# A change to a kernel

A Trainium2 kernel in Tile. Each change is traced through the code before it is run; then its result is given, and at the end why.

## The inputs

From the reference program:

~~~python
D_MODEL = 1024
BATCH = 1
SEQ = 1024
DEPTH = 1
GRID_W = 64
CTX_LEN = 256
EPS = 1e-6
N_MOD = 6
D_RNN = 1024
RG_BLOCKS = 8
RG_BLOCK = D_RNN // RG_BLOCKS
CONV_W = 4
CONV_PAD_L = 2
RG_C = 8.0
MLA_HEADS = 8
QK_NOPE = 64
QK_ROPE = 32
V_HEAD = 64
Q_LORA = 256
KV_LORA = 128
ROPE_BASE = 10000.0
ATTN_SCALE = (QK_NOPE + QK_ROPE) ** -0.5
Q_BLOCK = 128
N_BRANCH = 2
N_EXPERTS = 16
CAPACITY_FACTOR = 2
D_EXPERT = 1024
SPLIT_POINTS = (D_RNN, 2 * D_RNN, 2 * D_RNN + Q_LORA, 2 * D_RNN + Q_LORA + KV_LORA, 2 * D_RNN + Q_LORA + KV_LORA + QK_ROPE)
D_IN = 2 * D_RNN + Q_LORA + KV_LORA + QK_ROPE + N_BRANCH * D_MODEL
kernel_name = "hybrid_rglru_mla_ecmoe_diffusion_layer"
~~~

The reference program's inputs, by name, type and shape:

~~~text
x: float32 [1, 1024, 1024]
c: float32 [1, 1024]
ctx: float32 [1, 256, 1024]
c_ctx: float32 [1024]
w_ada: float32 [1, 1024, 6144]
b_ada: float32 [1, 6144]
g_norm1: float32 [1, 1024]
g_norm2: float32 [1, 1024]
w_in: float32 [1, 1024, 4512]
conv_w: float32 [1, 4, 1024]
conv_b: float32 [1, 1024]
rg_wa: float32 [1, 2, 8, 128, 128]
rg_ba: float32 [1, 2, 1024]
rg_wx: float32 [1, 2, 8, 128, 128]
rg_bx: float32 [1, 2, 1024]
rg_lambda: float32 [1, 2, 1024]
w_rnn_out: float32 [1, 1024, 1024]
g_q_lora: float32 [1, 256]
w_uq: float32 [1, 256, 768]
g_kv_lora: float32 [1, 128]
w_uk: float32 [1, 128, 512]
w_uv: float32 [1, 128, 512]
g_q_nope: float32 [1, 64]
g_q_rope: float32 [1, 32]
g_k_nope: float32 [1, 64]
g_k_rope: float32 [1, 32]
w_mla_out: float32 [1, 512, 1024]
w_o: float32 [1, 1024, 1024]
w_router: float32 [1, 1024, 16]
w_e_gate: float32 [1, 16, 1024, 1024]
w_e_up: float32 [1, 16, 1024, 1024]
w_e_down: float32 [1, 16, 1024, 1024]
~~~

## The kernel

This version passes the check below. Parts that the changes do not touch are left out, as marked.

~~~python
from contextlib import ExitStack
import concourse.bass as bass
import concourse.tile as tile
from concourse import mybir
from concourse._compat import with_exitstack
import concourse._compat as _compat
def _warn_once_fixed(msg, *args, **kwargs):
    kwargs.pop("level", None)
    pass
_compat.warn_once_per_call_stack = _warn_once_fixed
_compat.log.warn_once_per_call_stack = _warn_once_fixed
try:
    import concourse.bass as _b
    _b.log.warn_once_per_call_stack = _warn_once_fixed
except Exception:
    pass
F32 = mybir.dt.float32
F32R = mybir.dt.float32r
I32 = mybir.dt.int32
U32 = mybir.dt.uint32
AF = mybir.ActivationFunctionType
OP = mybir.AluOpType
AX = mybir.AxisListType
P = 128
D = 1024
KD = D // P
SEQ = 1024
NT = SEQ // P
CTX = 256
NCT = CTX // P
TOK = CTX + SEQ
NKT = TOK // P
EPS = 1e-6
HEADS = 8
NOPE = 64
ROPE = 32
HR = ROPE // 2
QD = NOPE + ROPE
KA = QD + 1
VH = 64
QL = 256
KVL = 128
Z2 = QL + KVL + ROPE
SCALE = QD ** -0.5
NE = 16
CAP = 128
C_QKV = 2 * D
C_ZG = 2 * D + Z2
NEG = -3.0e38
@with_exitstack
def layer_kernel(ctx: ExitStack, tc: tile.TileContext, I, rope_tab, out, dbg=None):
    nc = tc.nc
    PSUM = bass.MemoryType.PSUM
    DRAM = bass.MemoryType.DRAM
    def pool(name, **kw):
        return tc.tile_pool(name=name, bufs=1, reuse_waits="tile", **kw)
    x, w_in, w_ada = I["x"][0], I["w_in"][0], I["w_ada"][0]
    consts = ctx.enter_context(tc.tile_pool(name="consts", bufs=1))
    wst = ctx.enter_context(tc.tile_pool(name="wst", bufs=1))
    dram = ctx.enter_context(tc.tile_pool(name="scratch", bufs=1, space=DRAM))
    ps = {}
    def open_psum(name):
        if ps:
            ps["g"].__exit__(None, None, None)
        ps["g"] = pool(name, space=PSUM)
        ps["p"] = ps["g"].__enter__()
    open_psum("ps1")
    def pa(name="pa"):
        return ps["p"].tile([P, 1024], F32, name=name, tag="a", bufs=3)
    def pb(name="pb"):
        return ps["p"].tile([P, 512], F32, name=name, tag="b", bufs=2)
    def split(h, l, src):
        nc.scalar.copy(h, src)
        nc.vector.tensor_tensor(l, src, h.bitcast(F32), OP.subtract)
    def mm3(o, lh, ll, rh, rl, start, stop):
        nc.tensor.matmul(o, lh, rh, start=start, stop=False)
        nc.tensor.matmul(o, lh, rl, start=False, stop=False)
        nc.tensor.matmul(o, ll, rh, start=False, stop=stop)
    def wsplit(src, shape, rt="wr", ht="wh", lt="wl", rb=4, hb=3, lb=3, pl=None, rpl=None):
        pl = pl or wst
        raw = (rpl or pl).tile([P] + shape, F32, name=rt, tag=rt, bufs=rb)
        nc.sync.dma_start(raw, src)
        h = pl.tile([P] + shape, F32R, name=ht, tag=ht, bufs=hb)
        l = pl.tile([P] + shape, F32R, name=lt, tag=lt, bufs=lb)
        split(h, l, raw)
        return h, l
    def krows(w, c0, n):
        return w[:, c0:c0 + n].rearrange("(k p) n -> p k n", p=P)
    def bcast(ap, n):
        return bass.AP(tensor=ap.tensor, offset=ap.offset, ap=[[0, P], [1, n]])
    q_d = dram.tile([HEADS, P, NT, KA], F32, name="q_d")
    k_d = dram.tile([HEADS, P, NKT, KA], F32, name="k_d")
    v_d = dram.tile([HEADS, P, NKT, VH], F32, name="v_d")
    ge_d = dram.tile([KD, P, SEQ], F32, name="ge_d")
    s0_d = dram.tile([KD, P, SEQ], F32, name="s0_d")
    s1_d = dram.tile([KD, P, SEQ], F32, name="s1_d")
    rn_d = dram.tile([KD, P, SEQ], F32, name="rn_d")
    h2_d = dram.tile([SEQ, D], F32, name="h2_d")
    mod_d = dram.tile([4, D], F32, name="mod_d")
    p1c = pool("p1")
    p1 = p1c.__enter__()
    jp = p1.tile([P, P], I32, name="jp")
    nc.gpsimd.iota(jp, pattern=[[1, P]], base=0, channel_multiplier=-1)
    ident = consts.tile([P, P], F32, name="ident")
    nc.vector.tensor_scalar(ident, jp, 0.0, None, op0=OP.is_equal)
    ones = consts.tile([P, 1], F32, name="ones")
    nc.vector.memset(ones, 1.0)
    eps = consts.tile([P, 2], F32, name="eps")
    nc.vector.memset(eps[:, 0:1], EPS)
    nc.vector.memset(eps[:, 1:2], -0.5)
    def rsqrt(ap, shape):
        h = eps[:, 1:2].to_broadcast(shape) if len(shape) == 2 else eps[:, 1:2, None].to_broadcast(shape)
        nc.gpsimd.tensor_tensor(ap, ap, h, OP.pow)
    invn = consts.tile([P, 22], F32, name="invn")
# ... lines 115 to 117 left out
    invq = consts.tile([P, 2, HEADS], F32, name="invq")
    nc.vector.memset(invq[:, 0], 1.0 / (NOPE * SCALE * SCALE))
    nc.vector.memset(invq[:, 1], 1.0 / (ROPE * SCALE * SCALE))
    crow = p1.tile([16, P], F32, name="crow")
# ... lines 122 to 124 left out
    for _ in range(14):
# ... lines 126 to 128 left out
    sc = consts.tile([P, KD, 2], F32, name="sc")
    nc.scalar.activation(sc.rearrange("p k w -> p w k"), cp[:, 0:16].rearrange("p (w k) -> p w k", w=2), AF.Silu)
    xnp = tc.tile_pool(name="xnp", bufs=1, side="right")
    xn_pool = xnp.__enter__()
    xh = xn_pool.tile([P, KD, TOK], F32R, name="xh")
    xl = xn_pool.tile([P, KD, TOK], F32R, name="xl")
    groups = [(1, [(x, i) for i in range(0, 4)], CTX), (1, [(x, i) for i in range(4, 8)], CTX + 512),
              (0, [(I["ctx"][0], i) for i in range(NCT)], 0)]
    XT, SS = {}, {}
    def load_x(g):
        ss = p1.tile([P, 8], F32, name="ss", bufs=3)
        SS[g] = ss
        XT[g] = []
        for j, (src, i) in enumerate(groups[g][1]):
            xt = p1.tile([P, D], F32, name="xt", bufs=10)
            nc.sync.dma_start(xt, src[i * P:(i + 1) * P, :])
            XT[g].append(xt)
    def stat_x(g):
        ss, n = SS[g], len(XT[g])
        for j, xt in enumerate(XT[g]):
            junk = pa("junk")
            nc.scalar.activation(junk, xt, AF.Square, accum_out=ss[:, j:j + 1])
        nc.vector.tensor_scalar(ss[:, :n], ss[:, :n], 1.0 / D, EPS, op0=OP.mult, op1=OP.add)
        rsqrt(ss[:, :n], [P, n])
        for j, xt in enumerate(XT[g]):
            nc.vector.tensor_scalar(xt, xt, ss[:, j:j + 1], None, op0=OP.mult)
    modp = [pa("modp") for _ in range(2)]
    WA = []
    for k in range(KD):
        wa = p1.tile([P, 2 * D], F32, name="wa", bufs=3)
        nc.sync.dma_start(wa, w_ada[k * P:(k + 1) * P, 0:2 * D])
        WA.append(wa)
        if k == 4:
            load_x(0)
            stat_x(0)
        for m in range(2):
            for n in range(2):
                nc.tensor.matmul(modp[m][0:2, n * 512:(n + 1) * 512], sc[:, k, :],
                                 wa[:, m * D + n * 512:m * D + (n + 1) * 512], start=(k == 0), stop=(k == KD - 1))
    rows = p1.tile([120, P], F32, name="rows")
    r0 = 0
    RO = {}
    for nm, ap, n in (("g1", I["g_norm1"].rearrange("o (k p) -> (o k) p", p=P), 8),
# ... lines 172 to 175 left out
                      ("bx", I["rg_bx"].rearrange("o d (k p) -> (o d k) p", p=P), 16),
                      ("lam", I["rg_lambda"].rearrange("o d (k p) -> (o d k) p", p=P), 16),
                      ("g2", I["g_norm2"].rearrange("o (k p) -> (o k) p", p=P), 8)):
        nc.sync.dma_start(rows[r0:r0 + n, :], ap)
# ... lines 180 to 183 left out
    colv = consts.tile([P, 120], F32, name="colv")
    nc.vector.tensor_copy(colv, colp[:, :120])
    def col(nm, j, n=1):
        return colv[:, RO[nm] + j:RO[nm] + j + n]
    mo = consts.tile([P, 16, 2], F32, name="mo")
    mrow = p1.tile([2, 2, D], F32, name="mrow")
# ... lines 190 to 193 left out
    for m in range(2):
        for k in range(KD):
            nc.tensor.transpose(modv[:, m * KD + k, :], mrow[:, m, k * P:(k + 1) * P], ident[0:2, 0:2])
    nc.vector.tensor_tensor(mo, modv, col("bada", 0, 16)[:, :, None].to_broadcast([P, 16, 2]), OP.add)
    A1 = consts.tile([P, KD, 2], F32, name="A1")
    nc.vector.scalar_tensor_tensor(A1, mo[:, 8:16, :], 1.0,
                                   col("g1", 0, 8)[:, :, None].to_broadcast([P, 8, 2]),
                                   op0=OP.add, op1=OP.mult)
    B1 = mo[:, 0:8, :]
    def norm_x(g):
        lat, tiles, off = groups[g]
        w, n = (0 if lat else 1), len(tiles)
        for k in range(KD):
            pt = pb("pt")
            for j in range(n):
                nc.tensor.transpose(pt[:, j * P:(j + 1) * P], XT[g][j][:, k * P:(k + 1) * P], ident)
            t = p1.tile([P, 512], F32, name="t", bufs=3)
            nc.scalar.activation(t[:, :n * P], pt[:, :n * P], AF.Identity, scale=A1[:, k, w:w + 1], bias=B1[:, k, w:w + 1])
            h = xh[:, k, off:off + n * P]
            nc.vector.tensor_copy(h, t[:, :n * P])
            nc.vector.tensor_tensor(xl[:, k, off:off + n * P], t[:, :n * P], h.bitcast(F32), OP.subtract)
    load_x(1)
    norm_x(0)
    stat_x(1)
    norm_x(1)
    load_x(2)
    stat_x(2)
    norm_x(2)
    p1c.__exit__(None, None, None)
    sp = consts.tile([P, 8, 16], F32, name="sp")
    lam = col("lam", 0, 16)
    nlam, mag, z, s, s2, p_, p8, m8 = (sp[:, j] for j in range(8))
    nc.vector.tensor_scalar(nlam, lam, -1.0, None, op0=OP.mult)
    nc.vector.tensor_tensor(mag, lam, nlam, OP.max)
    nc.scalar.activation(z, mag, AF.Exp, scale=-1.0)
    nc.vector.tensor_scalar(s2, z, 2.0, None, op0=OP.add)
    nc.vector.reciprocal(s2, s2)
    nc.vector.tensor_tensor(s, z, s2, OP.mult)
    nc.vector.tensor_tensor(s2, s, s, OP.mult)
    nc.vector.tensor_scalar(p_, s2, 1.0 / 19, None, op0=OP.mult)
    for k in range(8, 0, -1):
        nc.vector.scalar_tensor_tensor(p_, p_, 1.0 / (2 * k + 1), s2, op0=OP.add, op1=OP.mult)
    nc.vector.scalar_tensor_tensor(p_, p_, 1.0, s, op0=OP.add, op1=OP.mult)
    nc.vector.tensor_scalar(nlam, nlam, 0.0, None, op0=OP.max)
    nc.vector.scalar_tensor_tensor(p_, p_, 2.0, nlam, op0=OP.mult, op1=OP.add)
    nc.vector.tensor_scalar(p8, p_, 8.0, None, op0=OP.mult)
    nc.vector.tensor_scalar(m8, p_, -8.0, None, op0=OP.mult)
    LT = slice(CTX, TOK)
    items = [(krows(w_in, D + b * P, P), [KD, P]) for b in range(KD)]
    def gate_item(b):
        return ("g", b), [2, 2, P]
    sig_jobs = [(w, b) for b in range(KD) for w in range(2)]
    sig_plan = [2, 2, 2, 1, 1, 1, 2, 3]
    n_early = len(sig_jobs) - sum(sig_plan)
    def sig_item(w, b):
        return krows(w_in, C_ZG + w * D + b * P, P), [KD, P]
    items += [sig_item(*j) for j in sig_jobs[:n_early]]
    items.append((krows(w_in, 0, P), [KD, P]))
    n = n_early
    for b in range(KD):
        if b + 1 < KD:
            items.append((krows(w_in, (b + 1) * P, P), [KD, P]))
        items.append(gate_item(b))
        items += [sig_item(*j) for j in sig_jobs[n:n + sig_plan[b]]]
        n += sig_plan[b]
    items += [(krows(I["w_rnn_out"][0], b * P, P), [KD, P]) for b in range(KD)]
    items += [(krows(I["w_mla_out"][0], b * 2 * P, 2 * P), [4, 2 * P]) for _ in range(2) for b in range(KD // 2)]
    ahead = []
    taken = [0]
    def fetch():
        n = taken[0]
        while len(ahead) < min(n + 1, len(items)):
            src, shape = items[len(ahead)]
            raw = wst.tile([P] + shape, F32, name="wr", tag="wr", bufs=4)
            if isinstance(src, tuple):
                nc.sync.dma_start(raw[:, 0], I["rg_wa"][0, :, src[1]].rearrange("d i j -> i d j"))
                nc.sync.dma_start(raw[:, 1], I["rg_wx"][0, :, src[1]].rearrange("d i j -> i d j"))
            else:
                nc.sync.dma_start(raw, src)
            h = wst.tile([P] + shape, F32R, name="wh", tag="wh", bufs=3)
            l = wst.tile([P] + shape, F32R, name="wl", tag="wl", bufs=3)
            split(h, l, raw)
            ahead.append((h, l))
    def nextw(shape):
        n = taken[0]
        assert items[n][1] == shape, (items[n], shape)
        taken[0] = n + LOOK
        fetch()
        taken[0] = n + 1
        return ahead[n]
    LOOK = 2
    def zblock(dst, ctx_dst=None):
        h, l = nextw([KD, P])
        for n in range(2):
            sl = slice(CTX + n * 512, CTX + (n + 1) * 512)
            for k in range(KD):
                mm3(dst[:, n * 512:(n + 1) * 512], h[:, k, :], l[:, k, :], xh[:, k, sl], xl[:, k, sl],
                    k == 0, k == KD - 1)
        if ctx_dst is not None:
            for k in range(KD):
                mm3(ctx_dst, h[:, k, :], l[:, k, :], xh[:, k, 0:CTX], xl[:, k, 0:CTX], k == 0, k == KD - 1)
    with pool("p2") as p2:
        wqh = p2.tile([P, KD, Z2], F32R, name="wqh")
        wql = p2.tile([P, KD, Z2], F32R, name="wql")
        for j in range(4):
            raw = wst.tile([P, 2, Z2], F32, name="wr", tag="wr", bufs=4)
            nc.sync.dma_start(raw, w_in[2 * j * P:(2 * j + 2) * P, C_QKV:C_QKV + Z2].rearrange("(k p) n -> p k n", p=P))
            split(wqh[:, 2 * j:2 * j + 2], wql[:, 2 * j:2 * j + 2], raw)
        uq = [p2.tile([P, 2, HEADS * QD], F32R, name=f"uq{j}") for j in range(2)]
        for j in range(2):
            raw = wst.tile([P, HEADS * QD], F32, name="wr", tag="wr", bufs=4)
            nc.sync.dma_start(raw, I["w_uq"][0, j * P:(j + 1) * P, :])
            split(uq[0][:, j], uq[1][:, j], raw)
        ukv = [p2.tile([P, 2, 512], F32R, name=f"ukv{j}") for j in range(2)]
        raw = wst.tile([P, 2, 512], F32, name="wr", tag="wr", bufs=4)
# ... lines 309 to 311 left out
        gl = p2.tile([P, Z2], F32, name="gl")
# ... lines 313 to 315 left out
        gq = p2.tile([P, QD], F32, name="gq")
        nc.sync.dma_start(gq[:, 0:NOPE], bcast(I["g_q_nope"], NOPE))
        nc.sync.dma_start(gq[:, NOPE:QD], bcast(I["g_q_rope"], ROPE))
        gk = p2.tile([P, NOPE], F32, name="gk")
        nc.sync.dma_start(gk, bcast(I["g_k_nope"], NOPE))
        rt = p2.tile([P, NT, 2, HR], F32, name="rt")
        nc.sync.dma_start(rt, rope_tab.rearrange("(t p) w r -> p t w r", p=P))
        def rope(dst1, dst2, x1, x2, cs, sn, shape):
            tmp = p2.tile([P, 2, HEADS, HR], F32, name="rtmp", bufs=1)
            a, b = (tmp[:, j] if len(shape) == 3 else tmp[:, j, 0] for j in range(2))
            nc.vector.tensor_tensor(a, x1, sn, OP.mult)
            nc.vector.tensor_tensor(b, x2, sn, OP.mult)
            nc.vector.tensor_tensor(dst1, x1, cs, OP.mult)
            nc.vector.tensor_tensor(dst1, dst1, b, OP.subtract)
            nc.vector.tensor_tensor(dst2, x2, cs, OP.mult)
            nc.vector.tensor_tensor(dst2, dst2, a, OP.add)
        def zq(i):
            c0 = 0 if i >= NCT else QL
            zp = pb("zq")
            for k in range(KD):
                mm3(zp[:, c0:Z2], xh[:, k, i * P:(i + 1) * P], xl[:, k, i * P:(i + 1) * P],
                    wqh[:, k, c0:], wql[:, k, c0:], k == 0, k == KD - 1)
            return zp
        def qkv(i, zp, then):
            lat = i >= NCT
            t = i - NCT
            st = p2.tile([P, 40], F32, name="st", bufs=2)
            sq = p2.tile([P, HEADS * QD], F32, name="sq", bufs=1)
# ... lines 344 to 350 left out
            zn = p2.tile([P, Z2], F32, name="zn", bufs=2)
# ... lines 352 to 359 left out
            zh = p2.tile([P, 3, P], F32R, name="zh", bufs=1)
            zl = p2.tile([P, 3, P], F32R, name="zl", bufs=1)
            split(zh[:, m0:3], zl[:, m0:3], tp[:, m0 * P:3 * P].rearrange("p (m t) -> p m t", t=P))
            kv = pa("kv")
            for j in range(2):
                mm3(kv[:, j * 512:(j + 1) * 512], zh[:, 2], zl[:, 2], ukv[0][:, j], ukv[1][:, j], True, True)
            kview = kv[:, 0:512].rearrange("p (h d) -> p h d", d=NOPE)
            nc.scalar.activation(sq[:, 0:512], kv[:, 0:512], AF.Square)
# ... lines 368 to 370 left out
            kf = p2.tile([P, HEADS, KA], F32, name="kf", bufs=2)
# ... lines 372 to 376 left out
            if lat:
                kr = p2.tile([P, ROPE], F32, name="kr", bufs=2)
# ... lines 379 to 382 left out
            vf = p2.tile([P, 512], F32, name="vf", bufs=1)
            nc.scalar.copy(vf, kv[:, 512:1024])
            nc.sync.dma_start(v_d[:, :, i, :].rearrange("h p d -> p h d"), vf.rearrange("p (h d) -> p h d", d=VH))
            if not lat:
                return nzp
            qp = pa("qp")
            for n in range(2):
                for k in range(2):
                    mm3(qp[:, n * 512:n * 512 + 384], zh[:, k], zl[:, k], uq[0][:, k, n * 384:(n + 1) * 384],
                        uq[1][:, k, n * 384:(n + 1) * 384], k == 0, k == 1)
            qv = qp.rearrange("p (n c) -> p n c", c=512)[:, :, 0:384]
            sq2 = p2.tile([P, HEADS * QD], F32, name="sq2", bufs=1)
# ... lines 395 to 401 left out
            qf = p2.tile([P, HEADS, KA], F32, name="qf", bufs=2)
            nc.gpsimd.memset(qf[:, :, 0:1], 0.0)
            for n in range(2):
                q4 = qp[:, n * 512:n * 512 + 384].rearrange("p (h d) -> p h d", d=QD)
                hs = slice(4 * n, 4 * n + 4)
                nc.vector.tensor_tensor(qf[:, hs, 1:1 + NOPE], q4[:, :, 0:NOPE],
                                        st[:, 12 + 4 * n:16 + 4 * n][:, :, None].to_broadcast([P, 4, NOPE]), OP.mult)
                nc.vector.tensor_tensor(qf[:, hs, 1 + NOPE:], q4[:, :, NOPE:],
                                        st[:, 20 + 4 * n:24 + 4 * n][:, :, None].to_broadcast([P, 4, ROPE]), OP.mult)
            nc.vector.tensor_tensor(qf[:, :, 1:], qf[:, :, 1:], gq[:, None, :].to_broadcast([P, HEADS, QD]), OP.mult)
            qr = p2.tile([P, HEADS, ROPE], F32, name="qr", bufs=1)
            nc.vector.tensor_copy(qr, qf[:, :, 1 + NOPE:])
            cs = rt[:, t, 0][:, None, :].to_broadcast([P, HEADS, HR])
            sn = rt[:, t, 1][:, None, :].to_broadcast([P, HEADS, HR])
            rope(qf[:, :, 1 + NOPE:1 + NOPE + HR], qf[:, :, 1 + NOPE + HR:], qr[:, :, 0:HR], qr[:, :, HR:],
                 cs, sn, [P, HEADS, HR])
            nc.sync.dma_start(q_d[:, :, t, :].rearrange("h p d -> p h d"), qf)
            return nzp
        def fill_block(dst, fn):
            zz = pa("z1")
            zblock(zz)
            g = p2.tile([P, SEQ], F32, name="g", bufs=1)
            nc.scalar.activation(g, zz, fn)
            nc.sync.dma_start(dst, g)
        order = list(range(NCT, NKT)) + list(range(NCT))
        fill = [(ge_d[b], AF.Gelu_apprx_tanh) for b in range(KD)]
        fill += [((s0_d, s1_d)[w][b], AF.Sigmoid) for w, b in sig_jobs[:n_early]]
        fill_block(*fill.pop(0))
        zp = zq(order[0])
        for j, i in enumerate(order):
            zp = qkv(i, zp, lambda: zq(order[j + 1]) if j + 1 < len(order) else None)
            if fill:
                fill_block(*fill.pop(0))
    p3c = pool("p3")
    p3 = p3c.__enter__()
    if True:
        p4c = None
        def sig_block(dst, mid=None):
            zz = pa("zg")
            zblock(zz)
            if mid:
                mid()
            if p4c:
                sg = wst.tile([P, SEQ], F32, name="wr", tag="wr", bufs=4)
            else:
                sg = p3.tile([P, SEQ], F32, name="sg", tag="sg", bufs=1)
            nc.scalar.activation(sg, zz, AF.Sigmoid)
            nc.sync.dma_start(dst, sg)
        def conv_part(b):
            zc, zz = pb("z0c"), pa("z0")
            zblock(zz, zc[:, 0:CTX])
            xr = p3.tile([P, TOK], F32, name="xr", bufs=2)
            for o, src, n in ((0, zc, CTX), (CTX, zz, SEQ)):
                nc.scalar.activation(xr[:, o:o + n], src[:, 0:n], AF.Identity, scale=col("cw", 16 + b), bias=col("cb", b))
                for k in (0, 1, 3):
                    lo, hi = max(0, 2 - k), min(n, n + 2 - k)
                    nc.vector.scalar_tensor_tensor(xr[:, o + lo:o + hi], src[:, lo + k - 2:hi + k - 2], col("cw", 8 * k + b),
                                                   xr[:, o + lo:o + hi], op0=OP.mult, op1=OP.add)
            xrh = p3.tile([P, TOK], F32R, name="xrh", bufs=2)
            xrl = p3.tile([P, TOK], F32R, name="xrl", bufs=2)
            return xr, xrh, xrl
        def lru_part(b, xr, xrh, xrl):
            gh, gl_ = nextw([2, 2, P])
            gates = []
            for d in range(2):
                for g, bn in ((0, "ba"), (1, "bx")):
                    gc, gz = pb("gc"), pa("gz")
                    for n in range(2):
                        sl = slice(CTX + n * 512, CTX + (n + 1) * 512)
                        mm3(gz[:, n * 512:(n + 1) * 512], gh[:, g, d], gl_[:, g, d], xrh[:, sl], xrl[:, sl], True, True)
                    mm3(gc[:, 0:CTX], gh[:, g, d], gl_[:, g, d], xrh[:, 0:CTX], xrl[:, 0:CTX], True, True)
                    r = p3.tile([P, TOK], F32, name=("r", "i")[g], bufs=2)
                    bias = col(bn, d * 8 + b)
                    nc.scalar.activation(r[:, CTX:], gz, AF.Sigmoid, bias=bias)
                    nc.scalar.activation(r[:, 0:CTX], gc[:, 0:CTX], AF.Sigmoid, bias=bias)
                    gates.append(r)
            av, vv = [], []
            for d in range(2):
                v = p3.tile([P, TOK], F32, name="vv", bufs=2)
                nc.scalar.activation(v, gates[2 * d], AF.Tanh, scale=p8[:, d * 8 + b:d * 8 + b + 1])
                vv.append(v)
            for d in range(2):
                r, gi = gates[2 * d:2 * d + 2]
                a = p3.tile([P, TOK], F32, name="av", bufs=2)
                nc.scalar.activation(a, r, AF.Exp, scale=m8[:, d * 8 + b:d * 8 + b + 1])
                nc.vector.tensor_tensor(r, a, a, OP.mult)
                nc.vector.scalar_tensor_tensor(vv[d], r, 1.0, vv[d], op0=OP.add, op1=OP.mult)
                nc.gpsimd.tensor_tensor(gi, gi, xr, OP.mult)
                av.append(a)
            def rest():
                for d in range(2):
# ... lines 493 to 498 left out
                    else:
                        nc.vector.tensor_tensor_scan(r[:, 0:CTX][:, ::-1], a[:, 0:CTX][:, ::-1], gi[:, 0:CTX][:, ::-1],
                                                     0.0, OP.mult, OP.add)
                        nc.vector.tensor_tensor_scan(r[:, LT][:, ::-1], a[:, LT][:, ::-1], gi[:, LT][:, ::-1],
                                                     r[:, 0:1], OP.mult, OP.add)
                hf, hb = gates[0], gates[2]
                ge = p3.tile([P, SEQ], F32, name="ge", bufs=1)
# ... lines 506 to 511 left out
        def load_rn(n=None):
            for k in range(len(rh), n or min(len(rh) + 2, KD - 1)):
                t = wst.tile([P, SEQ], F32, name="wr", tag="wr", bufs=4)
                nc.sync.dma_start(t, rn_d[k])
                rh.append(p4.tile([P, SEQ], F32R, name=f"rh{k}"))
                rl.append(p4.tile([P, SEQ], F32R, name=f"rl{k}"))
                split(rh[k], rl[k], t)
        macc = {}
        def mod_step(j):
            m, k = divmod(j, KD)
            if k == 0:
                macc[m] = p3.tile([P, D], F32, name="acc", bufs=1)
# ... lines 524 to 526 left out
            raw = wst.tile([P, D], F32, name="wr", tag="wr", bufs=4)
            nc.sync.dma_start(raw, w_ada[k * P:(k + 1) * P, (2 + m) * D:(3 + m) * D])
            nc.vector.scalar_tensor_tensor(acc, raw, sc[:, k, 0:1], acc, op0=OP.mult, op1=OP.add)
            if k == KD - 1:
                row = p3.tile([1, D], F32, name="row", tag="sg", bufs=1)
                mp = pa("mp")
                for n in range(2):
                    sl = slice(n * 512, (n + 1) * 512)
                    nc.tensor.matmul(mp[0:1, sl], ones, acc[:, sl], start=True, stop=True)
                nc.scalar.copy(row, mp[0:1, :])
                nc.sync.dma_start(mod_d[m:m + 1, :], row)
        jobs = sig_jobs[n_early:]
        steps = list(range(4 * KD))
        with tc.manual_schedule(engines={mybir.EngineType.Activation}):
            nxt = conv_part(0)
            split(nxt[1], nxt[2], nxt[0])
            for b in range(KD):
# ... lines 544 to 549 left out
                for n in range(sig_plan[b]):
                    w, bb = jobs.pop(0)
                    if b == KD - 1 and n == 1:
                        assert not steps
                        p3c.__exit__(None, None, None)
                        p4c = pool("p4")
                        p4 = p4c.__enter__()
                    sig_block((s0_d, s1_d)[w][bb], rest if n == 0 else load_rn if b == KD - 1 else None)
                    for _ in range(3):
                        if steps:
                            mod_step(steps.pop(0))
            load_rn(KD)
    xnp.__exit__(None, None, None)
    wr = consts.tile([P, KD, NE], F32, name="wrt")
    nc.sync.dma_start(wr, krows(I["w_router"][0], 0, NE))
    mrow = p4.tile([16, P], F32, name="mrow2")
# ... lines 566 to 568 left out
    mc = p4.tile([P, 2, KD], F32, name="mc")
    nc.vector.tensor_copy(mc, mc_p[:, 0:16].rearrange("p (m k) -> p m k", m=2))
    nc.vector.scalar_tensor_tensor(mc[:, 1], mc[:, 1], 1.0, col("g2", 0, 8), op0=OP.add, op1=OP.mult)
    lb_p = pb("lb")
    for k in range(KD):
        nc.tensor.matmul(lb_p[:, 0:NE], mc[:, 0, k:k + 1].to_broadcast([P, P]), wr[:, k, :], start=(k == 0), stop=(k == KD - 1))
    lb = consts.tile([P, NE], F32, name="lb")
# ... lines 576 to 580 left out
    for e in range(2):
        for nm, val in (("h", 1.0), ("l", 0.0)):
            v = p5.tile([P, NKT, P], F32R, name=f"v{nm}{e}")
            vt[nm, e] = v
            o = slice(VH, P) if e == 0 else slice(0, VH)
            nc.vector.tensor_scalar(v[:, :, o], ident[:, None, 0:VH].to_broadcast([P, NKT, VH]), 0.0, val,
                                    op0=OP.mult, op1=OP.add)
    QT, dn, PR = {}, {}, {}
    FULL = (4, 9)
    vf = []
    for e in range(2):
        v = p5.tile([P, len(FULL), P], F32, name=f"vf{e}")
        nc.gpsimd.memset(v[:, :, slice(VH, P) if e == 0 else slice(0, VH)], 1.0)
        vf.append(v)
    pmt = ["b"]
    def pm1(name):
        return ps["p"].tile([P, 512], F32, name=name, tag=pmt[0], bufs=2 if pmt[0] == "b" else 3)
    def load_head(h):
        kraw = p5.tile([P, NKT, KA], F32, name="kraw", bufs=2)
        nc.sync.dma_start(kraw, k_d[h])
        qraw = p5.tile([P, NT, KA], F32, name="qraw", bufs=2)
        nc.sync.dma_start(qraw, q_d[h])
        vraw = p5.tile([P, NKT, VH], F32, name="vraw", bufs=2)
        nc.sync.dma_start(vraw, v_d[h])
        PR[h] = (qraw, kraw, vraw)
    def head_ops(h):
        e = h % 2
        qraw, kraw, vraw = PR.pop(h)
        qh = p5.tile([KA, SEQ], F32R, name="qh", bufs=2)
        ql = p5.tile([KA, SEQ], F32R, name="ql", bufs=2)
        kh = p5.tile([KA, TOK], F32R, name="kh", bufs=2)
        kl = p5.tile([KA, TOK], F32R, name="kl", bufs=2)
        mx = p5.tile([P, 4, NT], F32, name="mx", bufs=2)
        QT[h] = (qh, ql, kh, kl, mx)
        o = slice(0, VH) if e == 0 else slice(VH, P)
        def tr(src, n0, n1, dh, dl):
            def f():
                tp = pm1("qkt")
                for t in range(n0, n1):
                    nc.tensor.transpose(tp[0:KA, (t - n0) * P:(t - n0 + 1) * P], src[:, t, :], ident)
                split(dh[:, n0 * P:n1 * P], dl[:, n0 * P:n1 * P], tp[0:KA, 0:(n1 - n0) * P])
            return f
        def tv():
            nc.scalar.copy(vt["h", e][:, :, o], vraw)
            nc.gpsimd.tensor_tensor(vt["l", e][:, :, o], vraw, vt["h", e][:, :, o].bitcast(F32), OP.subtract)
            for n, kt in enumerate(FULL):
                nc.gpsimd.tensor_copy(vf[e][:, n, o], vraw[:, kt, :])
        def pmx(t, g):
            def f():
                pm = pm1("pm")
                nc.tensor.matmul(pm[:, 0:320], qh[:, t * P:(t + 1) * P], kh[:, g * 320:(g + 1) * 320],
                                 start=True, stop=True)
                nc.vector.tensor_reduce(mx[:, g, t:t + 1], pm[:, 0:320], axis=AX.X, op=OP.max)
            return f
        def fin(n):
            def f():
                tt = slice(4 * n, 4 * n + 4)
                nc.vector.tensor_tensor(mx[:, 0:2, tt], mx[:, 0:2, tt], mx[:, 2:4, tt], OP.max)
                nc.vector.tensor_tensor(mx[:, 0, tt], mx[:, 0, tt], mx[:, 1, tt], OP.max)
                mr = pm1("mr")
                for t in range(4):
                    nc.tensor.transpose(mr[0:1, t * P:(t + 1) * P], mx[:, 0, 4 * n + t:4 * n + t + 1], ident)
                nc.scalar.activation(qh[0:1, n * 512:(n + 1) * 512], mr[0:1, :], AF.Copy, scale=-1.0)
            return f
        slots = [[] for _ in range(4 * NKT)]
# ... lines 646 to 650 left out
        for i, f in enumerate(seq):
            slots[i * 34 // len(seq)].append(f)
        slots[35].append(fin(1))
        return slots
    load_head(0)
    load_head(1)
    pre = [f for fs in head_ops(0) for f in fs]
    for b in range(KD):
        h, l = nextw([KD, P])
        po = pa("ro")
        for k in range(KD):
            for n in range(2):
                sl = slice(n * 512, (n + 1) * 512)
                mm3(po[:, sl], h[:, k], l[:, k], rh[k][:, sl], rl[k][:, sl], k == 0, k == KD - 1)
        sg = p4.tile([P, SEQ], F32, name="s0", bufs=1)
        nc.sync.dma_start(sg, s0_d[b])
        nc.vector.tensor_tensor(sg, po, sg, OP.mult)
        nc.sync.dma_start(s0_d[b], sg)
        for _ in range(len(pre) if b == KD - 1 else max(0, 7 * (b - 1))):
            if pre:
                pre.pop(0)()
    p4c.__exit__(None, None, None)
    atp = pool("atp")
    at_pool = atp.__enter__()
    ath = at_pool.tile([P, 4, SEQ], F32R, name="ath")
    atl = at_pool.tile([P, 4, SEQ], F32R, name="atl")
    p6ac = pool("p6a")
    p6a = p6ac.__enter__()
    with pool("p5a") as p5a:
        def scores(h, kt, side=None):
            qh, ql, kh, kl, _ = QT[h]
            ks = slice(kt * P, (kt + 1) * P)
            pr = p5a.tile([P, SEQ], F32, name="pr", bufs=3)
            for n in range(2):
                if side:
                    side(n)
                sp_ = ps["p"].tile([P, 512], F32, name="s", bufs=3)
                sl = slice(n * 512, (n + 1) * 512)
                mm3(sp_, kh[:, ks], kl[:, ks], qh[:, sl], ql[:, sl], True, True)
                nc.scalar.activation(pr[:, sl], sp_, AF.Exp)
            if kt in FULL:
                return pr, None
            ph = p5a.tile([P, SEQ], F32R, name="ph", bufs=2)
            pl = p5a.tile([P, SEQ], F32R, name="pl", bufs=2)
            split(ph, pl, pr)
            return ph, pl
        def finish(h, po):
            e, j = h % 2, h // 2
            if e == 0:
                dn["n"] = p5a.tile([P, SEQ], F32, name="num", bufs=1)
                dn["d"] = p5a.tile([P, SEQ], F32, name="den", bufs=1)
            num, den = dn["n"], dn["d"]
            no, do = (slice(0, VH), slice(VH, P)) if e == 0 else (slice(VH, P), slice(0, VH))
            for n in range(2):
                sl = slice(n * 512, (n + 1) * 512)
                nc.scalar.copy(den[no, sl], po[n][do, :])
                nc.scalar.copy(num[no, sl], po[n][no, :])
            if e == 1:
                for n in range(8):
                    norm.append((j, num, den, slice(n * 128, (n + 1) * 128)))
        norm = []
        def norm_step():
            j, num, den, sl = norm.pop(0)
            nc.vector.reciprocal(den[:, sl], den[:, sl])
            nc.gpsimd.tensor_tensor(num[:, sl], num[:, sl], den[:, sl], OP.mult)
            split(ath[:, j, sl], atl[:, j, sl], num[:, sl])
        open_psum("ps5")
        pmt[0] = "pm"
        steps = [(h, kt) for h in range(HEADS) for kt in range(NKT)]
        with tc.manual_schedule(engines={mybir.EngineType.PE}):
            nxt = scores(0, 0)
            for i, (h, kt) in enumerate(steps):
                ph, pl = nxt
                if kt == 0:
                    po = [ps["p"].tile([P, 512], F32, name="po", bufs=2) for _ in range(2)]
# ... lines 726 to 728 left out
                def side(n):
                    for f in ops[4 * kt + n]:
                        f()
# ... lines 732 to 736 left out
                for n in range(2):
                    side(2 + n)
                    sl = slice(n * 512, (n + 1) * 512)
                    if pl is None:
                        nc.tensor.matmul(po[n], vf[h % 2][:, FULL.index(kt)], ph[:, sl], start=False, stop=kt == NKT - 1)
                    else:
                        mm3(po[n], vt["h", h % 2][:, kt], vt["l", h % 2][:, kt], ph[:, sl], pl[:, sl], kt == 0, kt == NKT - 1)
                if norm and kt > 1:
                    norm_step()
                if kt == NKT - 1:
                    finish(h, po)
            while norm:
                norm_step()
    p5c.__exit__(None, None, None)
    worder = []
    for e in range(-1, NE):
# ... lines 753 to 755 left out
    NME, NMA, NWR = 12, 17, 4
    xring, raws, used = [], [], [0]
    def load_raw():
# ... lines 759 to 767 left out
        raw = pl.tile([P, D], F32, name=tg, tag=tg, bufs=nb)
        nc.sync.dma_start(raw, I[nm][0, e, k * P:(k + 1) * P, :])
        raws.append(raw)
    pairs = []
    def split_raw():
        n = len(pairs)
        while len(raws) <= n:
            load_raw()
        h = wst.tile([P, D], F32R, name="wh", tag="wh", bufs=3)
        l = wst.tile([P, D], F32R, name="wl", tag="wl", bufs=3)
        split(h, l, raws[n])
        pairs.append((h, l))
    open_psum("ps6")
    aff = consts.tile([P, 4, 2, NE], F32, name="aff")
    with pool("p6b", side="right") as p6b, pool("p6", side="right") as p6:
        def merged():
            return [p6.tile([P, KD, 512], F32R, name=nm, tag=nm, bufs=1) for nm in ("mh", "ml")]
        mh, ml = merged()
        bc = {}
        for m in range(3):
            bc[m] = p6.tile([P, D], F32, name=f"bc{m}")
            nc.sync.dma_start(bc[m], bcast(mod_d[m], D))
        g2b = p6.tile([P, D], F32, name="h2", bufs=2)
        nc.sync.dma_start(g2b, bcast(I["g_norm2"], D))
        nc.vector.scalar_tensor_tensor(bc[2], bc[2], 1.0, g2b, op0=OP.add, op1=OP.mult)
        for hf in range(2):
            ts = slice(hf * 512, (hf + 1) * 512)
            if hf == 1:
                mh, ml = merged()
            for bb in range(KD // 2):
                h, l = nextw([4, 2 * P])
                po = pa("mo")
                for u in range(2):
                    ws = slice(u * P, (u + 1) * P)
                    for k in range(4):
                        mm3(po[:, u * 512:(u + 1) * 512], h[:, k, ws], l[:, k, ws], ath[:, k, ts], atl[:, k, ts], k == 0, k == 3)
                for u in range(2):
                    b = 2 * bb + u
                    a0 = p6a.tile([P, 512], F32, name="a0", bufs=4)
                    nc.sync.dma_start(a0, s0_d[b][:, ts])
                    s1 = p6a.tile([P, 512], F32, name="s1", bufs=4)
# ... lines 809 to 812 left out
            if hf == 1:
                p6ac.__exit__(None, None, None)
                atp.__exit__(None, None, None)
                p7e = tc.tile_pool(name="p7e", bufs=1, reuse_waits="tile")
                xring.append((ctx.enter_context(p7e), "me", NME))
                while len(raws) < NME:
                    load_raw()
            xt, stt = [], []
            for n in range(2):
                ns = slice(n * 512, (n + 1) * 512)
                wo = []
                for j in range(4):
                    if hf == 1 and n == 1 and j < 3:
                        split_raw()
                    wo.append(wsplit(I["w_o"][0][2 * j * P:(2 * j + 2) * P, ns].rearrange("(k p) n -> p k n", p=P),
                                     [2, 512], ht="woh", lt="wol", hb=5, lb=5, pl=p6b, rpl=wst))
                if n == 0:
                    lg = pa("lg")
                for t in range(4):
                    tt = hf * 4 + t
                    po = pb("xo")
                    for k in range(KD):
                        h, l = wo[k // 2]
                        mm3(po, mh[:, k, t * P:(t + 1) * P], ml[:, k, t * P:(t + 1) * P], h[:, k % 2], l[:, k % 2],
                            k == 0, k == KD - 1)
                    if n == 0:
                        xx = p6.tile([P, D], F32, name="xx", bufs=4)
                        nc.sync.dma_start(xx, x[tt * P:(tt + 1) * P, :])
                        xt.append(xx)
                        stt.append(p6.tile([P, 8], F32, name="st6", bufs=5))
                    xx, st = xt[t], stt[t]
                    tmp = p6.tile([P, 512], F32, name="xtmp", bufs=2)
                    nc.vector.tensor_tensor(tmp, po, bc[0][:, ns], OP.mult)
                    nc.vector.tensor_tensor(xx[:, ns], xx[:, ns], tmp, OP.add)
                    tp = pa("xnt")
                    for k in range(4):
                        nc.tensor.transpose(tp[:, k * P:(k + 1) * P], xx[:, n * 512 + k * P:n * 512 + (k + 1) * P], ident)
                    xnt = p6.tile([P, 512], F32, name="xnt", bufs=2)
# ... lines 851 to 864 left out
                    nc.vector.scalar_tensor_tensor(af, af, st[:, 1:2], lb, op0=OP.mult, op1=OP.add)
                    nc.vector.tensor_reduce(st[:, 2:3], af, axis=AX.X, op=OP.max, negate=True)
                    nc.scalar.activation(af, af, AF.Exp, bias=st[:, 2:3], accum_out=st[:, 3:4])
                    nc.vector.reciprocal(st[:, 3:4], st[:, 3:4])
                    nc.vector.tensor_scalar(af, af, st[:, 3:4], None, op0=OP.mult)
                    h2 = p6.tile([P, D], F32, name="h2", bufs=2)
                    nc.scalar.activation(h2, xx, AF.Identity, scale=st[:, 1:2])
                    nc.gpsimd.tensor_tensor(h2, h2, bc[2], OP.mult)
                    nc.gpsimd.tensor_tensor(h2, h2, bc[1], OP.add)
                    nc.sync.dma_start(h2_d[tt * P:(tt + 1) * P, :], h2)
    gcol = consts.tile([P, NE], F32, name="gcol")
    icol = consts.tile([P, NE], I32, name="icol")
    with pool("p7a", side="right") as p7a, pool("p7", side="right") as p7:
        xring.append((p7a, "ma", NMA))
        bc5 = p7.tile([P, D], F32, name="bc5")
        nc.sync.dma_start(bc5, bcast(mod_d[3], D))
        VT = ("hdh", "hdl", "y", "silu")
# ... lines 882 to 884 left out
        Vs = [p7.tile([32, 512], F32, name=f"V{j}", tag=VT[j], bufs=1) for j in range(3)]
        vals = p7.tile([32, CAP], F32, name="vals")
        idx = p7.tile([32, CAP], U32, name="idx")
        pk = p7.tile([32, 4, CAP], F32, name="pk", tag=VT[3], bufs=1)
        sl4 = p7.tile([P, 4, 32], F32, name="sl4")
        V = Vs[0]
        nc.vector.tensor_copy(V, ap_[0:32, :])
        for r in range(CAP // 8):
            v8 = vals[:, 8 * r:8 * r + 8]
            nc.vector.max(v8, V)
            W = V
            if r + 1 < CAP // 8:
                V2 = Vs[(r + 1) % 3]
                nc.vector.match_replace(V2, v8, V, NEG)
                V = V2
# ... lines 900 to 908 left out
        vA, iA, vB, iB = sl4[:, 0, 0:16], sl4[:, 1, 0:16], sl4[:, 2, 16:32], sl4[:, 3, 16:32]
        nc.vector.tensor_tensor(gcol, vA, vB, OP.max)
        msk = consts.tile([P, NE], F32, name="msk")
        nc.vector.tensor_tensor(msk, vA, vB, OP.is_ge)
# ... lines 913 to 916 left out
        XG, G, H = {}, {}, {}
        out_rows = out[0]
        def wk(nm, e, k):
            assert worder[used[0]] == (nm, e, k)
            used[0] += 1
            while len(pairs) < used[0]:
                split_raw()
            return pairs[used[0] - 1]
        def tsplit(src, nm):
            nb = 2 if nm == "xg" else 1
            hh = p7.tile([P, KD, P], F32R, name=nm + "h", tag=nm + "h", bufs=nb)
            ll = p7.tile([P, KD, P], F32R, name=nm + "l", tag=nm + "l", bufs=nb)
            for n in range(2):
                tp = pb(nm + "t")
                for k in range(4):
                    kk = 4 * n + k
                    nc.tensor.transpose(tp[:, k * P:(k + 1) * P], src[:, kk * P:(kk + 1) * P], ident)
                split(hh[:, 4 * n:4 * n + 4], ll[:, 4 * n:4 * n + 4], tp.rearrange("p (k t) -> p k t", t=P))
            return hh, ll
        def gather(e):
            xg = p7.tile([P, D], F32, name="xg", tag="xg", bufs=1)
            nc.gpsimd.indirect_dma_start(out=xg, out_offset=None, in_=h2_d,
                                         in_offset=bass.IndirectOffsetOnAxis(ap=icol[:, e:e + 1], axis=0))
            XG[e] = tsplit(xg, "xg")
        def proj(nm, e, op_):
            po = pa(nm)
            for k in range(KD):
                h, l = wk(nm, e, k)
                for n in range(2):
                    sl = slice(n * 512, (n + 1) * 512)
                    mm3(po[:, sl], op_[0][:, k], op_[1][:, k], h[:, sl], l[:, sl], k == 0, k == KD - 1)
            return po
        def gate(e):
            po = proj("w_e_gate", e, XG[e])
            s = p7.tile([P, D], F32, name="silu", tag="silu", bufs=1)
            nc.scalar.activation(s, po, AF.Silu)
            G[e] = s
        def up(e):
            po = proj("w_e_up", e, XG[e])
            hid = p7.tile([P, D], F32, name="hid", tag="hid", bufs=1)
            nc.vector.tensor_tensor(hid, po, G.pop(e), OP.mult)
            H[e] = hid
        def down(e):
            op_ = tsplit(H.pop(e), "hd")
            po = proj("w_e_down", e, op_)
            y = p7.tile([P, D], F32, name="y", tag="y", bufs=1)
            nc.vector.scalar_tensor_tensor(y, po, gcol[:, e:e + 1], bc5, op0=OP.mult, op1=OP.mult)
            nc.gpsimd.indirect_dma_start(out=out_rows, out_offset=bass.IndirectOffsetOnAxis(ap=icol[:, e:e + 1], axis=0),
                                         in_=y, in_offset=None, compute_op=OP.add)
# ... lines 966 to 974 left out
_INS = ["x", "c", "ctx", "c_ctx", "w_ada", "b_ada", "g_norm1", "g_norm2", "w_in", "conv_w", "conv_b", "rg_wa", "rg_ba",
        "rg_wx", "rg_bx", "rg_lambda", "w_rnn_out", "g_q_lora", "w_uq", "g_kv_lora", "w_uk", "w_uv", "g_q_nope",
        "g_q_rope", "g_k_nope", "g_k_rope", "w_mla_out", "w_o", "w_router", "w_e_gate", "w_e_up", "w_e_down"]
def _rope_table():
    import numpy as _np
    rows = _np.repeat(_np.arange(SEQ // 64, dtype=_np.float32), 64)
    cols = _np.tile(_np.arange(64, dtype=_np.float32), SEQ // 64)
    n = ROPE // 4
    inv = (_np.float32(10000.0) ** (-_np.arange(n, dtype=_np.float32) / _np.float32(n))).astype(_np.float32)
    ang = _np.concatenate([rows[:, None] * inv, cols[:, None] * inv], axis=-1).astype(_np.float32)
    return _np.ascontiguousarray(_np.stack([_np.cos(ang), _np.sin(ang)], axis=1).astype(_np.float32))
def kernel(**inputs):
# ... lines 987 to 993 left out
    for name in _INS:
        a = _np.ascontiguousarray(inputs[name])
        arrays[f"in_{name}_dram"] = a
        args[name] = nc.dram_tensor(f"in_{name}_dram", a.shape, _mybir.dt.from_np(a.dtype), kind="ExternalInput").ap()
    tab = _rope_table()
    arrays["rope_dram"] = tab
    rope = nc.dram_tensor("rope_dram", tab.shape, _mybir.dt.float32, kind="ExternalInput").ap()
    out = nc.dram_tensor("out_0_dram", (1, SEQ, D), _mybir.dt.float32, kind="ExternalOutput").ap()
# ... lines 1002 to 1006 left out
~~~

## The check

Each version is built for the chip and then run in the instruction-level simulator with its race detector on. The run must end, and the outputs must be finite and agree with the reference within bounds. A version can fail by a data race, a semaphore race, a deadlock, NaN or inf, wrong values, a read of memory that it has not written, or a refusal by the build. The simulator fills memory that was never written with NaN and refuses most reads of bytes that still belong to an earlier tile. Tile gives a tile its slot at its first write; tiles of one tag take their slots in the order in which the code first writes them, while other ready work may be reordered; a deadlock over slots is found when the kernel is built.

## Change 1, to the kernel above

~~~diff
--- before.py
+++ after.py
@@ -146,7 +146,7 @@
     def stat_x(g):
         ss, n = SS[g], len(XT[g])
         for j, xt in enumerate(XT[g]):
-            junk = pa("junk")
+            junk = p1.tile([P, D], F32, name="junk", bufs=1)
             nc.scalar.activation(junk, xt, AF.Square, accum_out=ss[:, j:j + 1])
         nc.vector.tensor_scalar(ss[:, :n], ss[:, :n], 1.0 / D, EPS, op0=OP.mult, op1=OP.add)
         rsqrt(ss[:, :n], [P, n])
@@ -212,32 +212,6 @@
             h = xh[:, k, off:off + n * P]
             nc.vector.tensor_copy(h, t[:, :n * P])
             nc.vector.tensor_tensor(xl[:, k, off:off + n * P], t[:, :n * P], h.bitcast(F32), OP.subtract)
-    load_x(1)
-    norm_x(0)
-    stat_x(1)
-    norm_x(1)
-    load_x(2)
-    stat_x(2)
-    norm_x(2)
-    p1c.__exit__(None, None, None)
-    sp = consts.tile([P, 8, 16], F32, name="sp")
-    lam = col("lam", 0, 16)
-    nlam, mag, z, s, s2, p_, p8, m8 = (sp[:, j] for j in range(8))
-    nc.vector.tensor_scalar(nlam, lam, -1.0, None, op0=OP.mult)
-    nc.vector.tensor_tensor(mag, lam, nlam, OP.max)
-    nc.scalar.activation(z, mag, AF.Exp, scale=-1.0)
-    nc.vector.tensor_scalar(s2, z, 2.0, None, op0=OP.add)
-    nc.vector.reciprocal(s2, s2)
-    nc.vector.tensor_tensor(s, z, s2, OP.mult)
-    nc.vector.tensor_tensor(s2, s, s, OP.mult)
-    nc.vector.tensor_scalar(p_, s2, 1.0 / 19, None, op0=OP.mult)
-    for k in range(8, 0, -1):
-        nc.vector.scalar_tensor_tensor(p_, p_, 1.0 / (2 * k + 1), s2, op0=OP.add, op1=OP.mult)
-    nc.vector.scalar_tensor_tensor(p_, p_, 1.0, s, op0=OP.add, op1=OP.mult)
-    nc.vector.tensor_scalar(nlam, nlam, 0.0, None, op0=OP.max)
-    nc.vector.scalar_tensor_tensor(p_, p_, 2.0, nlam, op0=OP.mult, op1=OP.add)
-    nc.vector.tensor_scalar(p8, p_, 8.0, None, op0=OP.mult)
-    nc.vector.tensor_scalar(m8, p_, -8.0, None, op0=OP.mult)
     LT = slice(CTX, TOK)
     items = [(krows(w_in, D + b * P, P), [KD, P]) for b in range(KD)]
     def gate_item(b):
@@ -282,6 +256,7 @@
         taken[0] = n + 1
         return ahead[n]
     LOOK = 2
+    NFIRST = 3
     def zblock(dst, ctx_dst=None):
         h, l = nextw([KD, P])
         for n in range(2):
@@ -292,6 +267,22 @@
         if ctx_dst is not None:
             for k in range(KD):
                 mm3(ctx_dst, h[:, k, :], l[:, k, :], xh[:, k, 0:CTX], xl[:, k, 0:CTX], k == 0, k == KD - 1)
+    taken[0] = NFIRST - 1
+    fetch()
+    taken[0] = 0
+    load_x(1)
+    load_x(2)
+    norm_x(0)
+    first = []
+    for _ in range(NFIRST):
+        zz = pa("z1")
+        zblock(zz)
+        first.append(zz)
+    stat_x(1)
+    norm_x(1)
+    stat_x(2)
+    norm_x(2)
+    p1c.__exit__(None, None, None)
     with pool("p2") as p2:
         wqh = p2.tile([P, KD, Z2], F32R, name="wqh")
         wql = p2.tile([P, KD, Z2], F32R, name="wql")
@@ -417,21 +408,41 @@
                  cs, sn, [P, HEADS, HR])
             nc.sync.dma_start(q_d[:, :, t, :].rearrange("h p d -> p h d"), qf)
             return nzp
-        def fill_block(dst, fn):
-            zz = pa("z1")
-            zblock(zz)
+        def fill_block(dst, fn, zz=None):
+            if zz is None:
+                zz = pa("z1")
+                zblock(zz)
             g = p2.tile([P, SEQ], F32, name="g", bufs=1)
             nc.scalar.activation(g, zz, fn)
             nc.sync.dma_start(dst, g)
         order = list(range(NCT, NKT)) + list(range(NCT))
         fill = [(ge_d[b], AF.Gelu_apprx_tanh) for b in range(KD)]
         fill += [((s0_d, s1_d)[w][b], AF.Sigmoid) for w, b in sig_jobs[:n_early]]
-        fill_block(*fill.pop(0))
+        for zz in first:
+            fill_block(*fill.pop(0), zz)
         zp = zq(order[0])
         for j, i in enumerate(order):
             zp = qkv(i, zp, lambda: zq(order[j + 1]) if j + 1 < len(order) else None)
             if fill:
                 fill_block(*fill.pop(0))
+    sp = consts.tile([P, 8, 16], F32, name="sp")
+    lam = col("lam", 0, 16)
+    nlam, mag, z, s, s2, p_, p8, m8 = (sp[:, j] for j in range(8))
+    nc.vector.tensor_scalar(nlam, lam, -1.0, None, op0=OP.mult)
+    nc.vector.tensor_tensor(mag, lam, nlam, OP.max)
+    nc.scalar.activation(z, mag, AF.Exp, scale=-1.0)
+    nc.vector.tensor_scalar(s2, z, 2.0, None, op0=OP.add)
+    nc.vector.reciprocal(s2, s2)
+    nc.vector.tensor_tensor(s, z, s2, OP.mult)
+    nc.vector.tensor_tensor(s2, s, s, OP.mult)
+    nc.vector.tensor_scalar(p_, s2, 1.0 / 19, None, op0=OP.mult)
+    for k in range(8, 0, -1):
+        nc.vector.scalar_tensor_tensor(p_, p_, 1.0 / (2 * k + 1), s2, op0=OP.add, op1=OP.mult)
+    nc.vector.scalar_tensor_tensor(p_, p_, 1.0, s, op0=OP.add, op1=OP.mult)
+    nc.vector.tensor_scalar(nlam, nlam, 0.0, None, op0=OP.max)
+    nc.vector.scalar_tensor_tensor(p_, p_, 2.0, nlam, op0=OP.mult, op1=OP.add)
+    nc.vector.tensor_scalar(p8, p_, 8.0, None, op0=OP.mult)
+    nc.vector.tensor_scalar(m8, p_, -8.0, None, op0=OP.mult)
     p3c = pool("p3")
     p3 = p3c.__enter__()
     if True:
~~~

### Trace

1. The diff, hunk by hunk.
- `stat_x`: `junk` moves from `pa("junk")` (PSUM tag "a") to `p1.tile([P, D], F32, name="junk", bufs=1)`, 4096 bytes per partition in SBUF.
- The calls `load_x(1)` to `norm_x(2)`, the exit of p1 and the `sp` arithmetic are cut from their old place.
- `NFIRST = 3` is added after `LOOK = 2`.
- After `zblock`: a preload of three items (tags wr, wh, wl), the loads of both x groups, `norm_x(0)`, three `zblock(zz)` into three `pa("z1")` tiles kept in `first`, then `stat_x(1)`, `norm_x(1)`, `stat_x(2)`, `norm_x(2)` and the exit of p1.
- `fill_block` takes an optional `zz`; the three kept tiles are drained by it at the start of p2's work.
- The `sp` block reappears after p2, before p3.

2. Junk and SBUF space. ScalarE writing an SBUF output with `accum_out` is a legal operand. Does p1 still fit?
   - wst: wr 4 x 4096 = 16384, wh 12288, wl 12288, total 40960.
   - xn pool: xh and xl at 8 x 1280 x 4 = 40960 each, total 81920.
   - p1: jp 512, crow 512, ss 96, xt 40960, wa 24576, rows 512, mrow 8192, t 6144, junk 4096, total 85600.
   - Printed consts, rounded to 32 bytes, come to 3264.
   - The sum is 211744 against about 212,800 (about 208 KiB), which leaves about 1,100 bytes. The Trainium skill's SBUF page gives the usable size only as about 208 KiB. Some constant lines are left out, so the margin is thin, but no printed line exceeds it.

3. Junk slots. One buffer is rewritten by each Square and nothing reads it, so each tile can release after its own activation. With four xt in group 0 this gives a chain of four ScalarE writes, with no slot cycle.

4. Item preload. `taken[0] = NFIRST - 1` is 2, and `fetch()` runs while `len(ahead) < min(3, len(items))`, so items 0, 1, 2 are loaded and fill the three wh and wl slots. Then `taken[0] = 0`.
   - First zblock: n = 0, taken 2, nothing more is loaded, taken 1.
   - Second: n = 1, taken 3, item 3 is loaded; its wh slot comes from item 0, whose matmuls the first zblock has already issued.
   - Third: n = 2, taken 4, item 4 takes item 1's slot.
   - The next call, inside p2, has n = 3 and loads item 5 over item 2, used by the third zblock.
   Shapes of items 0 to 7 are all `[KD, P]`, so the assert in `nextw` holds. No cycle arises here.

5. PSUM slots. Tag "a" has three buffers of two banks and tag "b" two of one bank, eight banks in all. The three z1 tiles occupy all of tag "a" until p2. Does anything between need another "a" tile? `stat_x` now uses SBUF, and `norm_x` uses `pt = pb("pt")`. Nothing asks for a fourth "a" slot before `for zz in first: fill_block(*fill.pop(0), zz)` reads the tiles. Thus p1 can finish and p2's `g` can take its space. The question of a deadlock closes on those lines.

6. x tiles. Groups hold 4, 4 and 2 tiles, ten in total, against `bufs=10`; ss has three uses against three buffers. Loading groups 1 and 2 together before `norm_x(0)` needs no release.

7. What the three early zblocks read. The body between the hunks is unchanged:
   `for n in range(2):` with `sl = slice(CTX + n * 512, CTX + (n + 1) * 512)` and `mm3(dst[:, n * 512:(n + 1) * 512], h[:, k, :], l[:, k, :], xh[:, k, sl], xl[:, k, sl], ...)`.
   - n = 0 reads xh and xl columns 256 to 767.
   - n = 1 reads columns 768 to 1279.
   Who has written these by then? `norm_x(g)` writes `xh[:, k, off:off + n * P]`. For group 0, off = CTX = 256 and n = 4, so columns 256 to 767 are written for k = 0 to 7. Group 1 has off = `CTX + 512` = 768 and writes columns 768 to 1279. Group 2 writes 0 to 255.

8. Order of those writes. Before the change all of `norm_x(0)`, `norm_x(1)`, `norm_x(2)` stood ahead of the first zblock. Now only `norm_x(0)` does; `norm_x(1)` comes after the loop over `NFIRST`. Could Tile move `norm_x(1)` ahead? Dependences are taken from the order in which the code accesses tiles. The matmul reads of columns 768 to 1279 are traced first, so the later writes become write-after-read and must wait for the matmuls. No schedule puts the data there first.
   - First trip: zblock 0, n = 0, k = 0 is good.
   - At n = 1, k = 0 the moving operand is `xh[:, 0, 768:1280]`, never written.
   - The middle trip, k = 4, and the last, k = 7, behave the same, in xl as well, and again for zblocks 1 and 2.

9. Could those bytes hold something valid under another name? xh and xl are allocated from `xnp` with `side="right"`, opened near the start, and the only printed writers of them are the copy and the subtract in `norm_x`. No earlier pool on the right side appears in the printed lines. The bytes are therefore unwritten, and the simulator holds NaN there. The moving operand feeds all three products of `mm3`, so half of each z1 tile is spoiled, and `nc.scalar.activation(g, zz, fn)` would carry that into `ge_d[0]`, `ge_d[1]` and `ge_d[2]`.

10. Remaining places. The moved `sp` block reads `col("lam", 0, 16)` from colv in consts, written long before; p8 and m8 are first named in `lru_part`, after p3 opens. The fill list pops entries 0 to 2 for `first`, matching items 0 to 2, so the destinations are right. `fill_block` with `zz=None` still allocates and computes. Hidden lines of `qkv` and `rest` do not affect the finding.

11. Weighing. Slots, PSUM and the item order close; SBUF space is tight without a proven excess. The certain fault on every schedule is the n = 1 half of the early zblocks, reading xh and xl columns 768 to 1279 before `norm_x(1)` has written them. NaN follows from that read, so the read comes first. The forecast is a failure by a read of memory never written, with NaN on the way as the nearest alternative label.

Verdict before the run: it reads memory that it has not written, or goes out of bounds (chance of passing: 3 in 100).

### Result

The version read memory that it had not written, or went out of bounds.

~~~text
RuntimeError: Attempt to read data for sbuf tensor xh_119 (id: 14) accessed memory that's uninitialized
~~~

## Trying a fix

Step 8 of the trace found this fault: the message's `xh_119` is the tile `xh`, and its uninitialized bytes are columns 768 to 1279, read at n = 1 of the early `zblock` calls. The repair moves only those halves behind `norm_x(1)`.

~~~diff
--- before.py
+++ after.py
@@ -258,7 +258,7 @@
     LOOK = 2
     NFIRST = 3
-    def zblock(dst, ctx_dst=None):
-        h, l = nextw([KD, P])
-        for n in range(2):
+    def zblock(dst, ctx_dst=None, w=None, halves=(0, 1)):
+        h, l = w or nextw([KD, P])
+        for n in halves:
             sl = slice(CTX + n * 512, CTX + (n + 1) * 512)
             for k in range(KD):
@@ -275,10 +275,12 @@
     norm_x(0)
     first = []
-    for _ in range(NFIRST):
+    for b in range(NFIRST):
         zz = pa("z1")
-        zblock(zz)
+        zblock(zz, w=ahead[b], halves=(0,))
         first.append(zz)
     stat_x(1)
     norm_x(1)
+    for zz in first:
+        zblock(zz, halves=(1,))
     stat_x(2)
     norm_x(2)
~~~

The early halves read only columns 256 to 767, written by `norm_x(0)`; the others follow `norm_x(1)`. Items 0 to 2 now keep all three wh and wl slots longer, but `ahead[b]` fetches nothing, and item 3 is fetched only after item 0's last matmuls. Each half of `z1` is its own PSUM bank with its own start. No tile is added. A hidden later fault is the remaining risk, so a pass is likely. Chance of passing: 88 in 100.

The patched version passed the check.

The pass confirms that, in the simulator, each half now reads columns already written; nothing was run on a chip. The patch cures the fault and adds no order between the writes of `xh` and `xl` and their readers beyond what the data needs. It gives up the early place of the second halves and, with them, of the fetches of items 3 and 4, which now follow `norm_x(1)` in the code. No other printed reader of xh or xl precedes its writer.

## Why change 1 failed

Program order fixes which write a read sees: Tile derives its dependences from the order in which the code accesses tiles, so a write traced after a read waits for it. The check refuses most reads of unwritten bytes, this matmul's read of `xh` among them. Before the change, all three `norm_x` calls stood ahead of every `zblock`.

A chip would be harmed: the matmuls would consume whatever those SBUF bytes held, and `ge_d[0]` to `ge_d[2]` would be wrong in their second halves (not run).

The trace in hindsight. The cause was right; steps 7 and 8 decided it. One side remark is false: step 10 says p8 and m8 "are first named in `lru_part`", but the moved block names both in its tuple and writes them; `lru_part` reads them. The sums recount: 85600 for p1, 3264 for the printed constants, 211744 in all, about 1,100 under about 212,800. The fit that step 2 left thin, because constant lines are left out, is settled: the failing version reached the simulator, and the patched version keeps those tiles and passes. The NaN route through `fill_block` in step 9 was not run; the read was refused first.

To carry over. When work is moved ahead of calls that fill its input tile in parts, list the range that every moved instruction reads, loop trip by loop trip, and match each range to a write earlier in the code.
